# A change to a kernel

A Trainium2 kernel in Tile. Each change is traced through the code before it is run; then its result is given, and at the end why.

## The inputs

From the reference program:

~~~python
D_MODEL = 1024
BATCH = 1
SEQ = 512
DEPTH = 2
CHUNK = 64
POOL_WIDTH = D_MODEL // 2
POOL_WINDOWS = (2, 4, 8, 16)
N_POOL_GROUPS = len(POOL_WINDOWS)
POOL_GROUP = POOL_WIDTH // N_POOL_GROUPS
SB_WIDTH = D_MODEL - POOL_WIDTH
SB_HEAD_DIM = 64
SB_HEADS = SB_WIDTH // SB_HEAD_DIM
Q_BLOCK = 128
IN_WIDTH = POOL_WIDTH + 3 * SB_WIDTH
D_FF = 2816
N_EXPERTS = 8
TOP_K = 2
EXPERT_FF = 2816
MOE_BLOCK = 256
N_DENSE = (DEPTH + 1) // 2
N_MOE = DEPTH // 2
DN_ALPHA = (2 * DEPTH) ** 0.25
DN_BETA = (8 * DEPTH) ** -0.25
LN_EPS = 1e-5
kernel_name = "hymba_pool_stickbreak_deepnorm_moe"
_drawn_inputs = setup_inputs
def setup_inputs(seed: int = 0) -> dict:
    key = jax.random.key(seed)
    ks = jax.random.split(key, 24)
    f32 = jnp.float32
    nrm = lambda k, shape, s: jax.random.normal(k, shape, f32) * s
    x = jax.random.normal(ks[0], (BATCH, SEQ, D_MODEL), f32)
    ln_in_g = 1.0 + nrm(ks[1], (D_MODEL,), 0.02)
    ln_in_b = nrm(ks[2], (D_MODEL,), 0.02)
    w_in = nrm(ks[3], (DEPTH, D_MODEL, IN_WIDTH), D_MODEL ** -0.5)
    w_in = w_in.at[:, :, POOL_WIDTH + 2 * SB_WIDTH:].multiply(DN_BETA)
    pool_w = nrm(ks[4], (DEPTH, N_POOL_GROUPS, POOL_GROUP, POOL_GROUP), POOL_GROUP ** -0.5)
    pool_scale = 1.0 + nrm(ks[5], (DEPTH, POOL_WIDTH), 0.1)
    w_out = nrm(ks[6], (DEPTH, D_MODEL, D_MODEL), D_MODEL ** -0.5) * DN_BETA
    ln1_g = 1.0 + nrm(ks[7], (DEPTH, D_MODEL), 0.02)
    ln1_b = nrm(ks[8], (DEPTH, D_MODEL), 0.02)
    ffn_wg = nrm(ks[9], (N_DENSE, D_MODEL, D_FF), D_MODEL ** -0.5)
    ffn_wu = nrm(ks[10], (N_DENSE, D_MODEL, D_FF), D_MODEL ** -0.5)
    ffn_wd = nrm(ks[11], (N_DENSE, D_FF, D_MODEL), D_FF ** -0.5) * DN_BETA
    moe_router = nrm(ks[12], (N_MOE, D_MODEL, N_EXPERTS), D_MODEL ** -0.5)
    moe_wg = nrm(ks[13], (N_MOE, N_EXPERTS, D_MODEL, EXPERT_FF), D_MODEL ** -0.5)
    moe_wu = nrm(ks[14], (N_MOE, N_EXPERTS, D_MODEL, EXPERT_FF), D_MODEL ** -0.5)
    moe_wd = nrm(ks[15], (N_MOE, N_EXPERTS, EXPERT_FF, D_MODEL), EXPERT_FF ** -0.5) * DN_BETA
    ln2_g = 1.0 + nrm(ks[16], (DEPTH, D_MODEL), 0.02)
    ln2_b = nrm(ks[17], (DEPTH, D_MODEL), 0.02)
    return {"x": x, "ln_in_g": ln_in_g, "ln_in_b": ln_in_b, "w_in": w_in, "pool_w": pool_w,
            "pool_scale": pool_scale, "w_out": w_out, "ln1_g": ln1_g, "ln1_b": ln1_b,
            "ffn_wg": ffn_wg, "ffn_wu": ffn_wu, "ffn_wd": ffn_wd, "moe_router": moe_router,
            "moe_wg": moe_wg, "moe_wu": moe_wu, "moe_wd": moe_wd, "ln2_g": ln2_g, "ln2_b": ln2_b}
def setup_inputs(seed=0):
    import zlib
    import numpy as np
    out = dict(_drawn_inputs(seed))
    spreads = {}
    factors = {}
    for name, (base, spread) in spreads.items():
        noise = np.random.default_rng([zlib.crc32(name.encode()), seed]).standard_normal(out[name].shape)
        drawn = base * np.exp(spread * noise) if base else spread * noise
        out[name] = __import__('jax').numpy.asarray(drawn.astype(out[name].dtype))
    for name, factor in factors.items():
        out[name] = (out[name] * factor).astype(out[name].dtype)
    return out
~~~

## The kernel

This version passes the check below. Parts that the changes do not touch are left out, as marked.

~~~python
from contextlib import ExitStack
import concourse.bass as bass
from concourse import mybir
from concourse.masks import make_identity
F32 = mybir.dt.float32
F32R = mybir.dt.float32r
F16 = mybir.dt.float16
BF16 = mybir.dt.bfloat16
I32 = mybir.dt.int32
U32 = mybir.dt.uint32
AF = mybir.ActivationFunctionType
ALU = mybir.AluOpType
AX = mybir.AxisListType
PSUM = mybir.MemoryType.PSUM if hasattr(mybir, "MemoryType") else bass.MemoryType.PSUM
DRAM = bass.MemoryType.DRAM
P = 128
D = 1024
S = 512
NT = S // P
KD = D // P
DEPTH = 2
# ... lines 22 to 24 left out
FF = 2816
NF = FF // P
NE = 8
ALPHA = (2 * DEPTH) ** 0.25
EPS = 1e-5
WS = 256.0
# ... lines 31 to 39 stand in the diff
HALVES = ((slice(512, W), (1, 3, 2)), (slice(0, 512), (0,)))
class Trunk:
    def __init__(self, tc, a):
        self.tc, self.nc, self.a = tc, tc.nc, a
    def constants(self, cp, fp):
        nc = self.nc
        self.ident = cp.tile([P, P], F32, name="ident")
        make_identity(nc, self.ident)
        ones = fp.tile([P, P], F32, name="ones")
        nc.gpsimd.memset(ones, -1.0)
        self.nones = cp.tile([P, P], F32R, name="nones")
# ... lines 51 to 56 left out
        self.ones16 = cp.tile([P, P], BF16, name="ones16")
        nc.gpsimd.memset(self.ones16, 1.0)
        self.before16 = cp.tile([P, P], BF16, name="before16")
        nc.gpsimd.affine_select(out=self.before16, in_=self.ones16, pattern=[[1, P]], base=0,
                                channel_multiplier=-1, compare_op=ALU.is_gt, fill=0.0)
        self.mhalf = cp.tile([P, 1], F32, name="mhalf")
        nc.vector.memset(self.mhalf, -0.5)
        self.rcnt = cp.tile([P, 16], F32, name="rcnt")
        for t in range(16):
            nc.gpsimd.memset(self.rcnt[:, t:t + 1], 1.0 / (t + 1))
        it = cp.tile([P, NE], I32, name="it")
# ... lines 68 to 73 stand in the diff
        ph = mp.tile([P, 4 * P], F32R, name="pw_h")
        nc.vector.tensor_copy(ph, raw)
        pl = mp.tile([P, 4 * P], F32R, name="pw_l")
        nc.vector.tensor_tensor(pl, raw, ph.bitcast(F32), op=ALU.subtract)
        ps = mp.tile([P, 4], F32, name="pw_s")
        nc.scalar.dma_start(ps, self.a["pool_scale"][l])
# ... lines 80 to 86 stand in the diff
    def split(self, raw, n):
        wh = self.wp.tile([P, 2048], F32R, tag="wh", name="wh")
        wl = self.wp.tile([P, 2048], F32R, tag="wl", name="wl")
        for c in range(0, n, 512):
            c = slice(c, min(c + 512, n))
            self.two(wh[:, c], wl[:, c], raw[:, c])
        return wh, wl
    def split16(self, raw, n):
        wh = self.wp.tile([P, 2048], F32R, tag="wh", name="wh")
        self.nc.scalar.activation(wh[:, :n], raw[:, :n], AF.Copy, scale=WS)
        wl = self.wp.tile([P, 2048], F16, tag="wl", name="wl16")
        self.nc.vector.scalar_tensor_tensor(wl[:, :n], raw[:, :n], WS, wh.bitcast(F32)[:, :n], op0=ALU.mult,
                                            op1=ALU.subtract)
        return wh, wl
    def unit(self, src, n=2048):
        return self.ahead.pop(0) if self.ahead else self.split(self.load(src, n), n)
# ... lines 103 to 109 stand in the diff
        gt = pool.tile([P, D], F32, tag=tag or "ln_g", name="gt", bufs=bufs)
        eng.dma_start(gt, g.to_broadcast([P, D]))
        bt = pool.tile([P, D], F32, tag=tag or "ln_b", name="bt", bufs=bufs)
        eng.dma_start(bt, b.to_broadcast([P, D]))
        return gt, bt
    def ln_stats(self, src, st, i):
        self.nc.vector.bn_stats(st[:, i, :], src[:, i * 512:(i + 1) * 512])
    def ln_tile(self, src, dst, gt, bt, st=None):
        nc, sp = self.nc, self.sp
        if st is None:
            st = sp.tile([P, 2, 6], F32, tag="st", name="st")
            self.ln_stats(src, st, 0)
        self.ln_stats(src, st, 1)
        mv = sp.tile([P, 2], F32, tag="mv", name="mv")
        nc.vector.bn_aggr(mv, st)
        ve = sp.tile([P, 1], F32, tag="ve", name="ve")
        nc.vector.tensor_scalar(ve, mv[:, 1:2], EPS, None, op0=ALU.add)
        rs = sp.tile([P, 1], F32, tag="rs", name="rs")
        nc.gpsimd.tensor_tensor(rs, ve, self.mhalf, op=ALU.pow)
        lo, hi = slice(0, 512), slice(512, D)
        nm = sp.tile([P, 1], F32, tag="nm", name="nm")
        nc.vector.tensor_scalar(nm, mv[:, 0:1], rs, -1.0, op0=ALU.mult, op1=ALU.mult)
        nc.scalar.activation(dst[:, hi], src[:, hi], AF.Identity, scale=rs, bias=nm)
        nc.vector.scalar_tensor_tensor(dst[:, lo], src[:, lo], mv[:, 0:1], gt[:, lo], op0=ALU.subtract, op1=ALU.mult)
        nc.vector.scalar_tensor_tensor(dst[:, lo], dst[:, lo], rs, bt[:, lo], op0=ALU.mult, op1=ALU.add)
        nc.gpsimd.tensor_tensor(dst[:, hi], dst[:, hi], gt[:, hi], op=ALU.mult)
        nc.gpsimd.tensor_tensor(dst[:, hi], dst[:, hi], bt[:, hi], op=ALU.add)
# ... lines 137 to 142 left out
            ps = pool.tile([P, 512], F32, tag="acc", name="tr")
# ... lines 144 to 147 left out
    def tok_major(self, ps, hs, w, tt, ks=range(KD)):
        mm = self.nc.tensor.matmul
        hh, hl = hs
        wh, wl = (t.rearrange("p (k c) -> p k c", c=256) for t in w)
        ts = slice(tt * P, (tt + 1) * P)
# ... lines 153 to 156 left out
    def chan_major(self, ps, hs, w, sub, ts=slice(0, S)):
        mm = self.nc.tensor.matmul
        hh, hl = hs
        wh, wl = (t.rearrange("p (k c) -> p k c", c=256)[:, :, sub * P:(sub + 1) * P] for t in w)
# ... lines 161 to 164 left out
    def two(self, h, l, src, scale=1.0):
        nc = self.nc
        nc.scalar.activation(h, src, AF.Copy, scale=scale)
        if scale == 1.0:
            nc.vector.tensor_tensor(l, src, h.bitcast(F32), op=ALU.subtract)
        else:
            nc.vector.scalar_tensor_tensor(l, src, scale, h.bitcast(F32), op0=ALU.mult, op1=ALU.subtract)
# ... lines 172 to 189 left out
        dh = self.bp.tile([P, S], F32R, tag="pr", name="pdh", bufs=4)
        dl = self.bp.tile([P, S], F32R, tag="pr", name="pdl", bufs=4)
# ... lines 192 to 198 left out
        ps = self.pa.tile([P, 512], F32, tag="acc", name="pool_ps")
# ... lines 200 to 204 left out
        nc, mm = self.nc, self.nc.tensor.matmul
# ... lines 206 to 234 left out
        nc, mm = self.nc, self.nc.tensor.matmul
# ... lines 236 to 252 left out
        nc, mm = self.nc, self.nc.tensor.matmul
# ... lines 254 to 257 left out
        o = self.pa.tile([P, 512], F32, tag="acc", name="o_ps")
# ... lines 259 to 265 left out
    def mixer(self, l, h, hs):
# ... lines 267 to 269 left out
        ctx = ExitStack()
# ... lines 271 to 281 left out
                ps = self.pa.tile([P, 512], F32, tag="acc", name="v_ps")
# ... lines 283 to 289 left out
                ps = self.pa.tile([P, 512], F32, tag="acc", name="qk_ps")
# ... lines 291 to 295 left out
        def pool(n):
            w = self.unit(win[6 + n])
            for s in range(2):
                ps = self.pa.tile([P, 512], F32, tag="acc", name="u_ps")
                self.chan_major(ps, hs, w, s)
                g = 2 * n + s
                maps.append((g, self.pool_group(g, ps, cat)))
# ... lines 303 to 305 left out
        zt, at = {}, {}
# ... lines 307 to 314 left out
            ps = self.pa.tile([P, 512], F32, tag="acc", name="mix_ps")
# ... lines 316 to 353 left out
        pt = self.pctx.enter_context(tc.tile_pool(name=f"pt{l}", bufs=6, space=PSUM))
        self.a2ctx = ExitStack()
        self.hp2 = self.a2ctx.enter_context(tc.tile_pool(name=f"act2{l}", bufs=1))
        with tc.tile_pool(name=f"ln1{l}", bufs=1) as lp:
            gt, bt = self.ln_params(lp, a["ln1_g"][l:l + 1], a["ln1_b"][l:l + 1])
            st = [lp.tile([P, 2, 6], F32, name=f"st{tt}") for tt in range(NT)]
            for n in range(2):
                for tt in range(NT):
                    w_out(n, late, tt, False)
                    if n == 1:
                        self.ln_stats(h[:, tt, :], st[tt], 0)
            hs = self.act_tiles(self.hp2)
            for n in (2, 3):
# ... lines 367 to 372 stand in the diff
                self.ln_tile(h[:, tt, :], h[:, tt, :], gt, bt, st[tt])
                if tt:
                    self.transpose_tile(hs, h[:, tt - 1, :], tt - 1, pt)
            self.todo = {NT - 1: lambda pool: self.transpose_tile(hs, h[:, NT - 1, :], NT - 1, pool)}
        self.pctx.close()
        return hs
    def ready(self, tt, pool):
# ... lines 380 to 386 stand in the diff
            hid = {}
            def act(f, g, u, sl):
                n = sl.stop - sl.start
                sg = dp.tile([P, S], F32, tag="sg", name="sg", bufs=2)
                nc.scalar.activation(sg[:, :n], g[:, :n], AF.Silu)
                nc.vector.tensor_tensor(sg[:, :n], sg[:, :n], u[:, :n], op=ALU.mult)
                self.two(hid[f][0][:, sl], hid[f][1][:, sl], sg[:, :n])
            def gu(f, w, sl=slice(0, S)):
                if f not in hid:
                    hid[f] = [dp.tile([P, S], F32R, tag=t, name=t, bufs=9) for t in ("th", "tl")]
                ps = [pd.tile([P, 512], F32, tag="acc", name=f"gu{s}") for s in range(2)]
# ... lines 398 to 403 left out
            def down(t, q, w, tt):
                f0, f1 = THIRDS[t]
                wh, wl = (x.rearrange("p (k c) -> p k c", c=256) for x in w)
                c = slice(q * 256, (q + 1) * 256)
                ts = slice(tt * P, (tt + 1) * P)
                ps = pd.tile([P, 512], F32, tag="acc", name="d_ps")
                for f in range(f0, f1):
                    for n, (x, v) in enumerate(((0, wh), (0, wl), (1, wh))):
                        nc.tensor.matmul(ps[:, :256], hid[f][x][:, ts], v[:, f - f0, :], start=(f == f0 and n == 0),
                                         stop=(f == f1 - 1 and n == 2))
                if t == 0:
                    nc.vector.scalar_tensor_tensor(h[:, tt, c], h[:, tt, c], ALPHA, ps[:, :256], op0=ALU.mult,
                                                   op1=ALU.add)
                else:
                    nc.vector.tensor_tensor(h[:, tt, c], h[:, tt, c], ps[:, :256], op=ALU.add)
            w2 = [self.unit(a["ffn_gu"][f]) for f in range(2)]
            for sl in (slice(0, S // 2), slice(S // 2, S)):
                for f in range(2):
                    gu(f, w2[f], sl)
                    self.ready(NT - 1, pd)
            done = 2
            for t, (f0, f1) in enumerate(THIRDS):
# ... lines 426 to 432 stand in the diff
                        for tt in range(NT):
                            down(t, q, w, tt)
            hs = self.act_tiles(self.hp)
            st = [dp.tile([P, 2, 6], F32, name=f"st{tt}") for tt in range(NT)]
            for q in range(2):
                w = down_w(2, q)
                for tt in range(NT):
                    down(2, q, w, tt)
                    if q == 1:
                        self.ln_stats(h[:, tt, :], st[tt], 0)
            ws = [down_w(2, q) for q in (2, 3)]
            self.prefetch(a["w_in"][1, 0])
            for tt in range(NT):
                for q in (2, 3):
                    down(2, q, ws[q - 2], tt)
                self.ln_tile(h[:, tt, :], h[:, tt, :], gt, bt, st[tt])
                if tt:
# ... lines 450 to 532 stand in the diff
                pp = pr.tile([P, NE], F32, tag="pos", name="pos")
# ... lines 534 to 558 stand in the diff
            sh = 1
            while sh < M:
                nx = rp.tile([P, M], F32, tag="pref", name="pref", bufs=2)
# ... lines 562 to 600 stand in the diff
            ps = self.py.tile([P, 512], F32, tag="tr", name="xt_ps")
            for k in (k0, k0 + 1):
                for b in range(2):
                    o = (k - k0) * N0 + b * HB
                    nc.tensor.transpose(ps[:, o:o + HB], xr[:, b, k * P:(k + 1) * P], self.ident[:HB, :HB])
            src = ps[:, :2 * N0].rearrange("p (k c) -> p k c", k=2)
            ks = slice(k0, k0 + 2)
            nc.scalar.activation(xT[:, ks, 0, :], src, AF.Copy, scale=XS)
            nc.vector.scalar_tensor_tensor(xT[:, ks, 1, :], src, XS, xT[:, ks, 0, :].bitcast(F32), op0=ALU.mult,
# ... lines 610 to 619 stand in the diff
        wh, wl = (t.rearrange("p (k c) -> p k c", c=256) for t in self.unit16(src))
        ps = self.pg.tile([P, 2, 512], F32, tag="gu", name="gu")
        for s in range(2):
            c = slice(s * P, (s + 1) * P)
            for k in range(KD):
                mm(ps[:, s, :2 * N0], wh[:, k, c], xT[:, k].rearrange("p a n -> p (a n)"), start=(k == 0), stop=False,
                   skip_group_check=True)
            for k in range(KD):
                mm(ps[:, s, :N0], wl[:, k, c], x16[:, k, :], start=False, stop=(k == KD - 1), skip_group_check=True)
        gu = ep.tile([P, 2, N0], F32, tag="gus", name="gus", bufs=2)
        nc.vector.tensor_reduce(gu, ps[:, :, :2 * N0].rearrange("p s (a n) -> p s n a", a=2), op=ALU.add, axis=AX.X)
        sg = ep.tile([P, N0], F32, tag="sg", name="sg", bufs=2)
# ... lines 632 to 647 stand in the diff
                n = f1 - f0
                w = self.unit16(wd[q][:, f0 * 256:f1 * 256], n * 256)
                wh, wl = (t.rearrange("p (k c) -> p k c", c=256) for t in w)
                for s in range(2):
                    c = slice(s * P, (s + 1) * P)
                    for f in range(f0, f1):
                        mm(acc[s][:, :2 * N0], wh[:, f - f0, c], hid[f][0].rearrange("p a n -> p (a n)"),
                           start=(f == 0), stop=False, skip_group_check=True)
# ... lines 656 to 683 stand in the diff
            nc.sync.dma_start(h[:, 0, :], a["x"][0:P, :])
            hs = self.act_tiles(self.hp)
            with tc.tile_pool(name="first", bufs=1) as fp:
                gt, bt = self.ln_params(fp, a["ln_in_g"], a["ln_in_b"], eng=nc.sync)
                for tt in range(1, NT):
                    nc.sync.dma_start(h[:, tt, :], a["x"][tt * P:(tt + 1) * P, :])
                self.constants(cp, fp)
# ... lines 691 to 704 stand in the diff
                self.a2ctx.close()
                self.hctx.close()
            for l in range(DEPTH):
                hs = self.mixer(l, h, hs)
# ... lines 709 to 720 stand in the diff
    def cols(w, units):
        return c(np.stack([w.reshape(KD, P, -1)[:, :, u].transpose(1, 0, 2).reshape(P, -1) for u in units]))
    r = np.arange
    w_in = np.asarray(i["w_in"])
    units = [r(1536, 1792), r(1792, 2048)]
    units += [np.concatenate([r(512 + P * p, 640 + P * p), r(1024 + P * p, 1152 + P * p)]) for p in range(4)]
    units += [r(0, 256), r(256, 512)]
    def gate_up(g, u):
        g, u = (np.asarray(t).reshape(-1, KD, P, NF, P) for t in (g, u))
        return c(np.stack([g, u], axis=4).transpose(0, 3, 2, 1, 4, 5).reshape(-1, NF, P, 2048))
    def down(w):
        return c(np.asarray(w).reshape(-1, NF, P, 4, 256).transpose(0, 3, 2, 1, 4).reshape(-1, 4, P, NF * 256))
# ... lines 733 to 761 left out
~~~

## The check

Each version is built for the chip and then run in the instruction-level simulator with its race detector on. The run must end, and the outputs must be finite and agree with the reference within bounds. A version can fail by a data race, a semaphore race, a deadlock, NaN or inf, wrong values, a read of memory that it has not written, or a refusal by the build. The simulator fills memory that was never written with NaN and refuses most reads of bytes that still belong to an earlier tile. Tile gives a tile its slot at its first write; tiles of one tag take their slots in the order in which the code first writes them, while other ready work may be reordered; a deadlock over slots is found when the kernel is built. The race detector takes semaphore waits and drains, with what follows from them, as order. Queue order serves between TensorE's matmuls and transposes, except in the row-tile case below; on another engine it does not order a compute instruction's write after an earlier compute instruction's read, whatever the distance. It also counts as data races, when nothing orders them, two engines on one PSUM bank and 32-partition quadrant, reads included; two matmuls from different row tiles of one tiling mode into one bank and quadrant; and two Pool instructions in which different Q7 cores both read or both write the same 16 partitions, the cores being counted from each operand's start partition. A wait on an engine's compute instruction covers its earlier compute instructions. Most reads of SBUF or PSUM bytes last written under another tensor's name are refused, padding included.

## Change 1, to the kernel above

~~~diff
--- before.py
+++ after.py
@@ -31,9 +31,9 @@
 XS = 1.0 / 256.0
 N0 = 144
 HB = N0 // 2
-NCHUNK = -(-S // N0)
-ROWS = NCHUNK * N0
-NOVF = 1024 // (N0 + 1)
+NC = -(-S // N0) - 1
+NOVF = 2 * S // (N0 + 1)
+YROWS = (NE - 1) * N0
 THIRDS = ((0, 8), (8, 15), (15, 22))
 ZOFF = (0, 512, 1024, 896)
 W = 1280
@@ -68,6 +68,22 @@
         nc.gpsimd.iota(it, pattern=[[1, NE]], base=0, channel_multiplier=0)
         self.iota8 = cp.tile([P, NE], F32, name="iota8")
         nc.vector.tensor_copy(self.iota8, it)
+        self.ident16 = cp.tile([P, P], F16, name="ident16")
+        nc.vector.tensor_copy(self.ident16, self.ident)
+        it = fp.tile([P, N0], I32, name="itj")
+        nc.gpsimd.iota(it, pattern=[[1, N0]], base=0, channel_multiplier=0)
+        self.iotaj = cp.tile([P, N0], F32, name="iotaj")
+        nc.vector.tensor_copy(self.iotaj, it)
+        it = fp.tile([P, NT], I32, name="itt")
+        nc.gpsimd.iota(it, pattern=[[P, NT]], base=0, channel_multiplier=1)
+        self.tok16 = cp.tile([P, NT], F16, name="tok16")
+        nc.vector.tensor_copy(self.tok16, it)
+        raw = fp.tile([P, KD * NE], F32, name="r_raw")
+        nc.scalar.dma_start(raw, self.a["moe_router"])
+        self.rt = cp.tile([P, KD, 2 * NE], F32R, name="rt")
+        r3 = raw.rearrange("p (k e) -> p k e", e=NE)
+        nc.vector.tensor_copy(self.rt[:, :, :NE], r3)
+        nc.vector.tensor_tensor(self.rt[:, :, NE:], r3, self.rt[:, :, :NE].bitcast(F32), op=ALU.subtract)
     def pool_params(self, l, mp):
         nc = self.nc
         raw = self.load(self.a["pool_w"][l], 4 * P)[:, :4 * P]
@@ -80,7 +96,7 @@
         return ph, pl, ps
     def load(self, src, n):
         self.n_raw += 1
-        pool = self.rps[0 if self.n_raw % 7 < 2 else -1]
+        pool = self.rps[0 if self.n_raw % 6 < 2 else -1]
         raw = pool.tile([P, 2048], F32, tag="raw", name="raw")
         self.nc.sync.dma_start(raw[:, :n], src)
         return raw
@@ -103,7 +119,7 @@
     def prefetch(self, src, n=2048):
         self.ahead.append(self.split(self.load(src, n), n))
     def unit16(self, src, n=2048):
-        return self.split16(self.load(src, n), n)
+        return self.ahead16.pop(0) if self.ahead16 else self.split16(self.load(src, n), n)
     def ln_params(self, pool, g, b, tag=None, bufs=1, eng=None):
         nc = self.nc
         eng = eng or nc.scalar
@@ -367,6 +383,8 @@
                 wu[n] = self.unit(a["w_out"][l, n])
             if l == 0:
                 self.prefetch(a["ffn_gu"][0])
+            else:
+                self.ahead16.append(self.unit16(a["moe_gu"][0, 0]))
             for tt in range(NT):
                 for n in (2, 3):
                     w_out(n, range(KD), tt, True)
@@ -380,7 +398,7 @@
         for t in sorted(self.todo):
             if t <= tt:
                 self.todo.pop(t)(pool)
-    def dense(self, h, hs, g2, b2, fill):
+    def dense(self, h, hs, g2, b2):
         nc, tc, a = self.nc, self.tc, self.a
         with tc.tile_pool(name="dense", bufs=1) as dp, tc.tile_pool(name="pd", bufs=8, space=PSUM) as pd:
             gt, bt = self.ln_params(dp, g2, b2)
@@ -426,7 +444,6 @@
                 while done < min(f1 + 1, NF):
                     gu(done, self.unit(a["ffn_gu"][done]))
                     done += 1
-                    fill(dp, 2)
                 if t < 2:
                     for q in range(4):
                         w = down_w(t, q)
@@ -450,83 +467,142 @@
                     self.transpose_tile(hs, h[:, tt - 1, :], tt - 1, pd)
             self.todo = {NT - 1: lambda pool: self.transpose_tile(hs, h[:, NT - 1, :], NT - 1, pool)}
         return hs
-    def moe(self, h, hs, X, out, g2, b2):
-        nc, tc, a, kp = self.nc, self.tc, self.a, self.cp
-        gates = kp.tile([P, NT, 2], F32, name="gates")
-        rows = kp.tile([P, NT, 2], I32, name="rows")
-        table = kp.tile([P, 2, 8], I32, name="table")
-        n_ovf = kp.tile([P, 1], I32, name="n_ovf")
-        self.route(h, hs, X, gates, rows, table, n_ovf)
+    def moe(self, h, hs, out, g2, b2):
+        nc, tc, a = self.nc, self.tc, self.a
+        kp = self.ctx.enter_context(tc.tile_pool(name="rv", bufs=1, side="right"))
+        R = self.rv = {}
+        for name, shape, dt in (("gates", [P, NT, 2], F32), ("oh", [P, NT, 2, NE], F32), ("pos", [P, NT, 2], F32),
+                                ("posm", [P, NT, NE], F32), ("ef", [P, NT, 2], F32), ("rows", [P, NT, 2], I32), ("table", [P, 2, 8], F32),
+                                ("n_ovf", [P, 1], I32), ("tab_e", [P, 8], I32), ("slots", [HB, NE, 2], I32),
+                                ("gate8", [P, NT, NE], F32), ("g7", [P, NT], F32), ("put", [HB, 2, S], F32R)):
+            R[name] = kp.tile(shape, dt, name=f"r_{name}")
+        self.route(h, hs)
         self.a2ctx.close()
         self.hctx.close()
         with tc.tile_pool(name="ex", bufs=1) as self.ep, \
-                tc.tile_pool(name="raw_b", bufs=5) as rb, \
+                tc.tile_pool(name="raw_b", bufs=4) as rb, \
                 tc.tile_pool(name="pg", bufs=2, space=PSUM) as self.pg, \
                 tc.tile_pool(name="py", bufs=2, space=PSUM) as self.py:
-            self.rps, self.n_raw = [self.rps[0], rb], -1
-            self.experts([(a["moe_gu"][e], a["moe_wd"][e], X[e * ROWS:e * ROWS + N0]) for e in range(NE)])
-            n = nc.values_load(n_ovf[0:1, 0:1], min_val=0, max_val=NOVF)
+            self.rps, self.n_raw = [self.rps[0], rb], 1
+            Y = self.Y
+            def store(e):
+                return lambda q, ys: nc.sync.dma_start(
+                    Y[e * N0:(e + 1) * N0, q * 256:(q + 1) * 256].rearrange("(b p) d -> p b d", p=HB), ys)
+            last = NE - 1
+            gather = lambda e: self.gather([R["slots"][:, e, b:b + 1] for b in range(2)])
+            xs, hid = gather(0), {}
+            for e in range(NE):
+                for f in range(len(hid), NF):
+                    hid[f] = self.gate_up(a["moe_gu"][e, f], xs)
+                done, hid = hid, {}
+                if e < last:
+                    xs = gather(e + 1)
+                    hid[0] = self.gate_up(a["moe_gu"][e + 1, 0], xs)
+                    self.down(a["moe_wd"][e], done, store(e))
+                if e == last - 1:
+                    self.collect(h, g2, b2)
+            self.down(a["moe_wd"][last], done, self.adder(h, R["put"], R["g7"]))
+            n = nc.values_load(R["n_ovf"][0:1, 0:1], min_val=0, max_val=NOVF)
             with tc.For_i(0, n) as i:
-                eng = [mybir.EngineType.SP]
-                e = nc.values_load(table[0:1, 0, bass.ds(i, 1)], engines=eng, min_val=0, max_val=NE - 1)
-                r = nc.values_load(table[0:1, 1, bass.ds(i, 1)], engines=eng, min_val=0, max_val=NE * ROWS - N0)
-                self.experts([(a["moe_gu"][bass.ds(e, 1)].rearrange("a f p c -> (a f) p c"),
-                               a["moe_wd"][bass.ds(e, 1)].rearrange("a q p c -> (a q) p c"), X[bass.ds(r, N0)])])
-        with tc.tile_pool(name="fin", bufs=1) as fp:
-            gt, bt = self.ln_params(fp, g2, b2)
+                self.overflow(i, h)
             for tt in range(NT):
-                ys = []
-                for s in range(2):
-                    y = fp.tile([P, D], F32, tag=f"y{s}", name="yg", bufs=NT)
-                    nc.gpsimd.indirect_dma_start(
-                        out=y, out_offset=None, in_=X,
-                        in_offset=bass.IndirectOffsetOnAxis(ap=rows[:, tt, s:s + 1], axis=0),
-                        bounds_check=NE * ROWS - 1, oob_is_err=False)
-                    ys.append(y)
-                f = fp.tile([P, D], F32, tag="yf", name="yf", bufs=NT)
-                nc.scalar.activation(f, ys[0], AF.Copy, scale=gates[:, tt, 0:1])
-                nc.vector.scalar_tensor_tensor(f, ys[1], gates[:, tt, 1:2], f, op0=ALU.mult, op1=ALU.add)
-                nc.vector.scalar_tensor_tensor(f, h[:, tt, :], ALPHA, f, op0=ALU.mult, op1=ALU.add)
-                self.ln_tile(f, f, gt, bt)
-                nc.sync.dma_start(out[tt * P:(tt + 1) * P, :], f)
-    def route(self, h, hs, X, gates, rows, table, n_ovf):
-        nc, tc, a = self.nc, self.tc, self.a
+                self.ln_tile(h[:, tt, :], h[:, tt, :], *self.ln2)
+                nc.sync.dma_start(out[tt * P:(tt + 1) * P, :], h[:, tt, :])
+    def overflow(self, i, h):
+        nc, ep, a, R = self.nc, self.ep, self.a, self.rv
+        cur = ep.tile([P, 2], F32, name="cur")
+        nc.vector.tensor_copy(cur, R["table"][:, :, bass.ds(i, 1)].rearrange("p a b -> p (a b)"))
+        me = ep.tile([P, NE], F32, name="me")
+        nc.vector.tensor_scalar(me, self.iota8, cur[:, 0:1], None, op0=ALU.is_equal)
+        pe = ep.tile([P, NT, NE], F32, tag="pe", name="pe")
+        nc.vector.tensor_tensor(pe, R["posm"], me[:, None, :].to_broadcast([P, NT, NE]), op=ALU.mult)
+        sel = ep.tile([P, NT], F32, name="sel")
+        nc.vector.tensor_reduce(sel, pe, op=ALU.add, axis=AX.X)
+        nc.vector.tensor_scalar(sel, sel, cur[:, 1:2], None, op0=ALU.subtract)
+        gate = ep.tile([P, NT], F32, name="gate")
+        nc.vector.tensor_tensor(pe, R["gate8"], me[:, None, :].to_broadcast([P, NT, NE]), op=ALU.mult)
+        nc.vector.tensor_reduce(gate, pe, op=ALU.add, axis=AX.X)
+        ps = self.py.tile([P, 512], F32, tag="tr", name="ov_ps")
+        for tt in range(NT):
+            hot = ep.tile([P, N0], F16, tag="hot", name="hot", bufs=1)
+            nc.vector.tensor_scalar(hot, self.iotaj, sel[:, tt:tt + 1], None, op0=ALU.is_equal)
+            pt = self.py.tile([P, 512], F32, tag="tr", name="put_ps")
+            for b in range(2):
+                bs = slice(b * HB, (b + 1) * HB)
+                nc.tensor.matmul(ps[:HB, b:b + 1], hot[:, bs], self.tok16[:, tt:tt + 1],
+                                 start=(tt == 0 and b == 0), stop=(tt == NT - 1), skip_group_check=True)
+                nc.tensor.matmul(pt[:HB, b * P:(b + 1) * P], hot[:, bs], self.ident16, start=True, stop=True)
+            nc.scalar.activation(R["put"][:, :, tt * P:(tt + 1) * P],
+                                 pt[:HB, :2 * P].rearrange("p (b t) -> p b t", b=2), AF.Copy)
+        idx = ep.tile([HB, 2], I32, name="idx")
+        nc.vector.tensor_copy(idx, ps[:HB, :2])
+        xs = self.gather([idx[:, b:b + 1] for b in range(2)])
+        e = nc.values_load(R["tab_e"][0:1, bass.ds(i, 1)], engines=[mybir.EngineType.SP], min_val=0, max_val=NE - 1)
+        gu = a["moe_gu"][bass.ds(e, 1)].rearrange("a f p c -> (a f) p c")
+        wd = a["moe_wd"][bass.ds(e, 1)].rearrange("a q p c -> (a q) p c")
+        hid = {f: self.gate_up(gu[f], xs) for f in range(NF)}
+        self.down(wd, hid, self.adder(h, R["put"], gate))
+    def collect(self, h, g2, b2):
+        nc, ep, R = self.nc, self.ep, self.rv
+        gb = ep.tile([P, 2, D], F32, tag="xT", name="gb", bufs=2)
+        nc.scalar.dma_start(gb[:, 0, :], g2.to_broadcast([P, D]))
+        nc.scalar.dma_start(gb[:, 1, :], b2.to_broadcast([P, D]))
+        self.ln2 = gb[:, 0, :], gb[:, 1, :]
+        for tt in range(NT):
+            yg = ep.tile([P, 2, D], F32, tag="xr", name="yg", bufs=1)
+            y = [yg[:, s, :] for s in range(2)]
+            for s, t in enumerate(y):
+                nc.gpsimd.indirect_dma_start(
+                    out=t, out_offset=None, in_=self.Y,
+                    in_offset=bass.IndirectOffsetOnAxis(ap=R["rows"][:, tt, s:s + 1], axis=0),
+                    bounds_check=YROWS - 1, oob_is_err=False)
+                nc.scalar.activation(t, t, AF.Copy, scale=R["gates"][:, tt, s:s + 1])
+            nc.scalar.activation(h[:, tt, :], h[:, tt, :], AF.Copy, scale=ALPHA)
+            nc.gpsimd.tensor_tensor(y[0], y[0], y[1], op=ALU.add)
+            nc.gpsimd.tensor_tensor(h[:, tt, :], h[:, tt, :], y[0], op=ALU.add)
+    def adder(self, h, put, gate):
+        nc, ep, mm = self.nc, self.ep, self.nc.tensor.matmul
+        def add(q, ys):
+            c = slice(q * 256, (q + 1) * 256)
+            y2 = [ep.tile([HB, 2, 256], F32R, tag=f"y2{i}", name="y2", bufs=1) for i in range(2)]
+            self.two(*y2, ys)
+            for tt in range(NT):
+                ps = self.pg.tile([P, 2, 512], F32, tag="gu", name="add_ps")[:, 0, :256]
+                n = 0
+                for b in range(2):
+                    for y in y2:
+                        mm(ps, put[:, b, tt * P:(tt + 1) * P], y[:, b, :], start=(n == 0), stop=(n == 3))
+                        n += 1
+                nc.vector.scalar_tensor_tensor(h[:, tt, c], ps, gate[:, tt:tt + 1], h[:, tt, c], op0=ALU.mult,
+                                               op1=ALU.add)
+        return add
+    def route(self, h, hs):
+        nc, tc, R = self.nc, self.tc, self.rv
         mm = nc.tensor.matmul
         with tc.tile_pool(name="route", bufs=1) as rp, \
                 tc.tile_pool(name="pr", bufs=2, space=PSUM) as pr:
-            raw = rp.tile([P, KD * NE], F32, name="r_raw")
-            nc.scalar.dma_start(raw, a["moe_router"])
-            rt = rp.tile([P, KD, 2 * NE], F32R, name="rt")
-            r3 = raw.rearrange("p (k e) -> p k e", e=NE)
-            nc.vector.tensor_copy(rt[:, :, :NE], r3)
-            nc.vector.tensor_tensor(rt[:, :, NE:], r3, rt[:, :, :NE].bitcast(F32), op=ALU.subtract)
             chosen = rp.tile([P, NT, NE], BF16, name="chosen")
+            slots = pr.tile([P, NE, 2], F32, name="slots", bufs=1)
             hh, hl = hs
             for tt in range(NT):
                 ts = slice(tt * P, (tt + 1) * P)
                 if tt == NT - 1:
                     self.ready(tt, pr)
+                nc.sync.dma_start(self.H[ts, :], h[:, tt, :])
                 ps = pr.tile([P, 3 * NE], F32, tag="lg", name="lg")
                 for k in range(KD):
-                    mm(ps[:, :2 * NE], hh[:, k, ts], rt[:, k, :], start=(k == 0), stop=(k == KD - 1))
+                    mm(ps[:, :2 * NE], hh[:, k, ts], self.rt[:, k, :], start=(k == 0), stop=(k == KD - 1))
                 for k in range(KD):
-                    mm(ps[:, 2 * NE:], hl[:, k, ts], rt[:, k, :NE], start=(k == 0), stop=(k == KD - 1))
+                    mm(ps[:, 2 * NE:], hl[:, k, ts], self.rt[:, k, :NE], start=(k == 0), stop=(k == KD - 1))
                 lg = rp.tile([P, NE], F32, tag="lgs", name="lgs", bufs=2)
                 nc.vector.tensor_reduce(lg, ps.rearrange("p (a e) -> p e a", a=3), op=ALU.add, axis=AX.X)
-                top = rp.tile([P, 8], F32, tag="top", name="top", bufs=2)
+                top = rp.tile([P, 8], F32, tag="top", name="top", bufs=4)
                 nc.vector.max(out=top, in_=lg)
                 ix = rp.tile([P, 8], U32, tag="ix", name="ix", bufs=2)
                 nc.vector.max_index(out=ix, in_max=top, in_values=lg)
-                ef = rp.tile([P, 2], F32, tag="ef", name="ef", bufs=2)
+                ef = R["ef"][:, tt, :]
                 nc.vector.tensor_copy(ef, ix[:, :2])
-                ex = rp.tile([P, 2], F32, tag="ex", name="ex", bufs=2)
-                nc.vector.tensor_scalar(ex, top[:, :2], top[:, 0:1], None, op0=ALU.subtract)
-                nc.scalar.activation(ex, ex, AF.Exp)
-                sm = rp.tile([P, 1], F32, tag="sm", name="sm", bufs=2)
-                nc.vector.tensor_tensor(sm, ex[:, 0:1], ex[:, 1:2], op=ALU.add)
-                nc.vector.reciprocal(sm, sm)
-                nc.vector.tensor_scalar(gates[:, tt, :], ex, sm, None, op0=ALU.mult)
-                oh = rp.tile([P, 2, NE], F32, tag="oh", name="oh", bufs=2)
+                oh = R["oh"][:, tt]
                 for s in range(2):
                     nc.vector.tensor_scalar(oh[:, s, :], self.iota8, ef[:, s:s + 1], None, op0=ALU.is_equal)
                 nc.vector.tensor_tensor(chosen[:, tt, :], oh[:, 0, :], oh[:, 1, :], op=ALU.add)
@@ -534,25 +610,41 @@
                 mm(pp, self.before16, chosen[:, tt, :], start=True, stop=(tt == 0))
                 for t2 in range(tt):
                     mm(pp, self.ones16, chosen[:, t2, :], start=False, stop=(t2 == tt - 1))
-                rf = rp.tile([P, 2], F32, tag="rf", name="rf", bufs=2)
+                pm = R["posm"][:, tt, :]
+                nc.vector.scalar_tensor_tensor(pm, pp, 1.0, chosen[:, tt, :], op0=ALU.add, op1=ALU.mult)
+                nc.vector.tensor_scalar(pm, pm, -1.0, None, op0=ALU.add)
+                hot = rp.tile([P, NE, N0], F16, tag="hot", name="hot", bufs=2)
+                for es in ((slice(0, 1), slice(1, NE)) if tt == NT - 1 else (slice(0, NE),)):
+                    n = es.stop - es.start
+                    nc.vector.tensor_tensor(hot[:, es, :], self.iotaj[:, None, :].to_broadcast([P, n, N0]),
+                                            pm[:, es].unsqueeze(2).to_broadcast([P, n, N0]), op=ALU.is_equal)
+                    for e in range(es.start, es.stop):
+                        for b in range(2):
+                            mm(slots[:HB, e, b:b + 1], hot[:, e, b * HB:(b + 1) * HB], self.tok16[:, tt:tt + 1],
+                               start=(tt == 0 and e == 0 and b == 0), stop=(tt == NT - 1), skip_group_check=True)
+                    if tt == NT - 1:
+                        nc.vector.tensor_copy(R["slots"][:, es, :], slots[:HB, es, :])
+                pt = pr.tile([P, 2, P], F32, tag="put", name="put", bufs=1)
+                for b in range(2):
+                    mm(pt[:HB, b, :], hot[:, NE - 1, b * HB:(b + 1) * HB], self.ident16, start=True, stop=True)
+                nc.scalar.activation(R["put"][:, :, ts], pt[:HB], AF.Copy)
+                ex = rp.tile([P, 2], F32, tag="ex", name="ex", bufs=2)
+                nc.vector.tensor_scalar(ex, top[:, :2], top[:, 0:1], None, op0=ALU.subtract)
+                nc.scalar.activation(ex, ex, AF.Exp)
+                sm = rp.tile([P, 1], F32, tag="sm", name="sm", bufs=2)
+                nc.vector.tensor_tensor(sm, ex[:, 0:1], ex[:, 1:2], op=ALU.add)
+                nc.vector.reciprocal(sm, sm)
+                nc.vector.tensor_scalar(R["gates"][:, tt, :], ex, sm, None, op0=ALU.mult)
                 pq = rp.tile([P, 2, NE], F32, tag="pq", name="pq", bufs=2)
-                for s in range(2):
-                    nc.vector.tensor_tensor(pq[:, s, :], oh[:, s, :], pp, op=ALU.mult)
-                nc.vector.tensor_reduce(rf, pq, op=ALU.add, axis=AX.X)
-                nc.vector.scalar_tensor_tensor(rf, ef, float(ROWS), rf, op0=ALU.mult, op1=ALU.add)
-                nc.vector.tensor_copy(rows[:, tt, :], rf)
-                for s in range(2):
-                    nc.gpsimd.indirect_dma_start(
-                        out=X, out_offset=bass.IndirectOffsetOnAxis(ap=rows[:, tt, s:s + 1], axis=0),
-                        in_=h[:, tt, :], in_offset=None, bounds_check=NE * ROWS - 1, oob_is_err=False)
-            NC = NCHUNK - 1
+                nc.vector.tensor_tensor(pq, oh, pm[:, None, :].to_broadcast([P, 2, NE]), op=ALU.mult)
+                nc.vector.tensor_reduce(R["pos"][:, tt, :], pq, op=ALU.add, axis=AX.X)
             cnt = pr.tile([P, NE], F32, tag="pos", name="cnt")
             for t2 in range(NT):
                 mm(cnt, self.ones16, chosen[:, t2, :], start=(t2 == 0), stop=(t2 == NT - 1))
+            M = NE * NC
             val = rp.tile([P, NE, NC], F32, name="val")
             for k in range(NC):
                 nc.vector.tensor_scalar(val[:, :, k], cnt, float((k + 1) * N0), None, op0=ALU.is_gt)
-            M = NE * NC
             vf = val.rearrange("p e k -> p (e k)")
             acc = rp.tile([P, M], F32, tag="pref", name="pref", bufs=2)
             nc.vector.tensor_copy(acc, vf)
@@ -562,39 +654,49 @@
                 nc.vector.tensor_copy(nx[:, :sh], acc[:, :sh])
                 nc.vector.tensor_tensor(nx[:, sh:], acc[:, sh:], acc[:, :M - sh], op=ALU.add)
                 acc, sh = nx, 2 * sh
-            nc.vector.tensor_copy(n_ovf, acc[:, M - 1:M])
-            ii = rp.tile([P, 8, M], I32, name="ii")
-            nc.gpsimd.iota(ii, pattern=[[1, 8], [0, M]], base=1, channel_multiplier=0)
-            sel = rp.tile([P, 8, M], F32, name="sel")
-            nc.vector.tensor_copy(sel, ii)
+            nc.vector.tensor_copy(R["n_ovf"], acc[:, M - 1:M])
+            def const(shape, pattern, base):
+                n = len(shape) - 1
+                ti = rp.tile(shape, I32, tag=f"ci{n}", name="ci")
+                nc.gpsimd.iota(ti, pattern=pattern, base=base, channel_multiplier=0)
+                tf = rp.tile(shape, F32, tag=f"cf{n}", name="cf", bufs=2)
+                nc.vector.tensor_copy(tf, ti)
+                return tf
+            sel = const([P, 8, M], [[1, 8], [0, M]], 1)
             nc.vector.tensor_tensor(sel, sel, acc[:, None, :].to_broadcast([P, 8, M]), op=ALU.is_equal)
             nc.vector.tensor_tensor(sel, sel, vf[:, None, :].to_broadcast([P, 8, M]), op=ALU.mult)
-            for s, pat in ((0, [[0, 8], [1, NE], [0, NC]]), (1, [[0, 8], [ROWS, NE], [N0, NC]])):
-                vi = rp.tile([P, 8, M], I32, tag="vi", name="vi")
-                nc.gpsimd.iota(vi, pattern=pat, base=(0, N0)[s], channel_multiplier=0)
-                vv = rp.tile([P, 8, M], F32, tag="vv", name="vv")
-                nc.vector.tensor_copy(vv, vi)
+            for s, pat in ((0, [[0, 8], [1, NE], [0, NC]]), (1, [[0, 8], [0, NE], [N0, NC]])):
+                vv = const([P, 8, M], pat, (0, N0)[s])
                 nc.vector.tensor_tensor(vv, vv, sel, op=ALU.mult)
-                tf = rp.tile([P, 8], F32, tag="tf", name="tf")
-                nc.vector.tensor_reduce(tf, vv, op=ALU.add, axis=AX.X)
-                nc.vector.tensor_copy(table[:, s, :], tf)
-    def experts(self, jobs):
-        first = self.gather(jobs[0])
-        hids = {}
-        n = len(jobs)
-        xs = {0: first}
-        for j in range(n):
-            hid = hids.setdefault(j, {})
-            for f in range(len(hid), NF):
-                hid[f] = self.gate_up(jobs[j][0][f], xs[j])
-            if j + 1 < n:
-                xs[j + 1] = self.gather(jobs[j + 1])
-                hids[j + 1] = {0: self.gate_up(jobs[j + 1][0][0], xs[j + 1])}
-            self.down(jobs[j], hids.pop(j))
-    def gather(self, job):
+                nc.vector.tensor_reduce(R["table"][:, s, :], vv, op=ALU.add, axis=AX.X)
+            nc.vector.tensor_copy(R["tab_e"], R["table"][:, 0, :])
+            J = NT * 2
+            oh = R["oh"].rearrange("p t s e -> p (t s) e")
+            gts = R["gates"].rearrange("p t s -> p (t s)")
+            gx = rp.tile([P, NT, NE, 2], F32, name="gx")
+            nc.vector.tensor_tensor(gx.rearrange("p t e s -> p t s e"), R["oh"],
+                                    R["gates"].unsqueeze(3).to_broadcast([P, NT, 2, NE]), op=ALU.mult)
+            nc.vector.tensor_reduce(R["gate8"], gx, op=ALU.add, axis=AX.X)
+            nc.vector.tensor_copy(R["g7"], R["gate8"][:, :, NE - 1])
+            pos = R["pos"].rearrange("p t s -> p (t s)")
+            use = rp.tile([P, J], F32, name="use")
+            nc.vector.tensor_scalar(use, pos, float(N0), None, op0=ALU.is_lt)
+            tmp = rp.tile([P, J], F32, name="tmp")
+            nc.vector.tensor_scalar(tmp, oh[:, :, NE - 1], -1.0, 1.0, op0=ALU.mult, op1=ALU.add)
+            nc.vector.tensor_tensor(use, use, tmp, op=ALU.mult)
+            nc.vector.tensor_tensor(gts, gts, use, op=ALU.mult)
+            row = rp.tile([P, J], F32, name="row")
+            nc.vector.scalar_tensor_tensor(row, R["ef"].rearrange("p t s -> p (t s)"), float(N0), pos, op0=ALU.mult,
+                                           op1=ALU.add)
+            nc.vector.tensor_tensor(row, row, use, op=ALU.mult)
+            nc.vector.tensor_copy(R["rows"].rearrange("p t s -> p (t s)"), row)
+    def gather(self, idx):
         nc, ep = self.nc, self.ep
         xr = ep.tile([HB, 2, D], F32, tag="xr", name="xr", bufs=1)
-        nc.sync.dma_start(xr, job[2].rearrange("(b p) d -> p b d", p=HB))
+        for b in range(2):
+            nc.gpsimd.indirect_dma_start(out=xr[:, b, :], out_offset=None, in_=self.H,
+                                         in_offset=bass.IndirectOffsetOnAxis(ap=idx[b], axis=0),
+                                         bounds_check=S - 1, oob_is_err=False)
         xT = ep.tile([P, KD, 2, N0], F32R, tag="xT", name="xT", bufs=2)
         x16 = ep.tile([P, KD, N0], F16, tag="x16", name="x16", bufs=2)
         for k0 in range(0, KD, 2):
@@ -610,10 +712,6 @@
                                            op1=ALU.subtract)
             nc.scalar.activation(x16[:, ks, :], xT[:, ks, 0, :].bitcast(F32), AF.Copy)
         return xT, x16
-    def both(self, ps, wh, wl, x, x16, n):
-        mm = self.nc.tensor.matmul
-        for k in range(n):
-            mm(ps[:, :2 * N0], wh(k), x(k), start=(k == 0), stop=False, skip_group_check=True)
     def gate_up(self, src, x):
         nc, ep, mm = self.nc, self.ep, self.nc.tensor.matmul
         xT, x16 = x
@@ -632,16 +730,27 @@
         nc.scalar.activation(sg, gu[:, 0, :], AF.Silu)
         hf = ep.tile([P, N0], F32, tag="hf", name="hf", bufs=2)
         nc.vector.scalar_tensor_tensor(hf, sg, XS, gu[:, 1, :], op0=ALU.mult, op1=ALU.mult)
-        hT = ep.tile([P, 2, N0], F32R, tag="hT", name="hT", bufs=24)
-        h16 = ep.tile([P, N0], F16, tag="h16", name="h16", bufs=24)
+        hT = ep.tile([P, 2, N0], F32R, tag="hT", name="hT", bufs=23)
+        h16 = ep.tile([P, N0], F16, tag="h16", name="h16", bufs=23)
         nc.scalar.activation(hT[:, 0, :], hf, AF.Copy)
         nc.gpsimd.tensor_tensor(hT[:, 1, :], hf, hT[:, 0, :].bitcast(F32), op=ALU.subtract)
         nc.gpsimd.tensor_copy(h16, hf)
         return hT, h16
-    def down(self, job, hid):
+    def down(self, wd, hid, put):
         nc, ep, mm = self.nc, self.ep, self.nc.tensor.matmul
-        wd, Yd = job[1], job[2]
-        ysb = ep.tile([HB, 2, D], F32, tag="ysb", name="ysb", bufs=1)
+        def end(q, acc):
+            tr = self.py.tile([P, 512], F32, tag="tr", name="yt_ps")
+            for s in range(2):
+                yT = ep.tile([P, N0], F32, tag="yT", name="yT", bufs=2)
+                nc.vector.tensor_reduce(yT, acc[s][:, :2 * N0].rearrange("p (a n) -> p n a", a=2), op=ALU.add,
+                                        axis=AX.X)
+                for b in range(2):
+                    nc.tensor.transpose(tr[:HB, (2 * b + s) * P:(2 * b + s + 1) * P], yT[:, b * HB:(b + 1) * HB],
+                                        self.ident)
+            ys = ep.tile([HB, 2, 256], F32, tag="ys", name="ys", bufs=2)
+            nc.scalar.activation(ys, tr[:HB, :].rearrange("p (b c) -> p b c", b=2), AF.Copy)
+            put(q, ys)
+        prev = None
         for q in range(4):
             acc = [self.py.tile([P, 512], F32, tag="y", name=f"y{s}") for s in range(2)]
             for f0, f1 in THIRDS:
@@ -656,28 +765,20 @@
                     for f in range(f0, f1):
                         mm(acc[s][:, :N0], wl[:, f - f0, c], hid[f][1], start=False, stop=(f == NF - 1),
                            skip_group_check=True)
-            tr = self.py.tile([P, 512], F32, tag="tr", name="yt_ps")
-            for s in range(2):
-                yT = ep.tile([P, N0], F32, tag="yT", name="yT", bufs=2)
-                nc.vector.tensor_reduce(yT, acc[s][:, :2 * N0].rearrange("p (a n) -> p n a", a=2), op=ALU.add,
-                                        axis=AX.X)
-                for b in range(2):
-                    nc.tensor.transpose(tr[:HB, (2 * b + s) * P:(2 * b + s + 1) * P], yT[:, b * HB:(b + 1) * HB],
-                                        self.ident)
-            nc.scalar.activation(ysb[:, :, q * 256:(q + 1) * 256], tr[:HB, :].rearrange("p (b c) -> p b c", b=2),
-                                 AF.Copy)
-        nc.sync.dma_start(Yd.rearrange("(b p) d -> p b d", p=HB), ysb)
+            end(q, acc)
     def build(self, dump=None):
         nc, tc, a = self.nc, self.tc, self.a
         with ExitStack() as ctx:
+            self.ctx = ctx
             pool = lambda name, bufs, **k: ctx.enter_context(tc.tile_pool(name=name, bufs=bufs, **k))
             cp = self.cp = pool("const", 1)
             self.sp = pool("small", 2)
-            self.rps, self.n_raw, self.ahead = [pool("raw", 2)], 0, []
+            self.rps, self.n_raw, self.ahead, self.ahead16 = [pool("raw", 2)], 0, [], []
             self.wp = pool("split", 3)
             hpool = pool("h", 1)
             dram = pool("dram", 1, space=DRAM)
-            X = dram.tile([NE * ROWS, D], F32, name="X")
+            self.H = dram.tile([S, D], F32, name="H")
+            self.Y = dram.tile([YROWS, D], F32, name="Y")
             self.hctx = ExitStack()
             self.hp = self.hctx.enter_context(tc.tile_pool(name="act", bufs=1))
             h = hpool.tile([P, NT, D], F32, name="h")
@@ -691,14 +792,6 @@
                 for tt in range(NT):
                     self.ln_tile(h[:, tt, :], h[:, tt, :], gt, bt)
             self.todo = {tt: lambda pool, tt=tt: self.transpose_tile(hs, h[:, tt, :], tt, pool) for tt in range(NT)}
-            self.zeroed = 0
-            def fill(pool, n):
-                for _ in range(n):
-                    if self.zeroed < NE * ROWS:
-                        z = pool.tile([P, D], F32, tag="z", name="z", bufs=1)
-                        nc.gpsimd.memset(z, 0.0)
-                        nc.sync.dma_start(X[self.zeroed:self.zeroed + P], z)
-                        self.zeroed += P
             def show():
                 for tt in range(NT):
                     nc.sync.dma_start(a["out"][tt * P:(tt + 1) * P, :], h[:, tt, :])
@@ -709,12 +802,12 @@
                 if dump == f"mix{l}":
                     return show()
                 if l == 0:
-                    hs = self.dense(h, hs, a["ln2_g"][l:l + 1], a["ln2_b"][l:l + 1], fill)
+                    hs = self.dense(h, hs, a["ln2_g"][l:l + 1], a["ln2_b"][l:l + 1])
                     if dump == "ffn0":
                         return show()
                     self.a2ctx.close()
                 else:
-                    self.moe(h, hs, X, a["out"], a["ln2_g"][l:l + 1], a["ln2_b"][l:l + 1])
+                    self.moe(h, hs, a["out"], a["ln2_g"][l:l + 1], a["ln2_b"][l:l + 1])
 def pack(i):
     import numpy as np
     c = np.ascontiguousarray
~~~

### Trace

Step 1, the hunks in order.
- Constants: `NC` = 3, `NOVF` = 1024 // 145 = 7, `YROWS` = 7·144 = 1008; `NCHUNK` and `ROWS` go.
- `constants`: adds `ident16`, `iotaj`, `tok16`, `rt`, the last three with sources in `fp`.
- `load`: modulus 6. `unit16` may pop `ahead16`. `mixer` at l = 1 preloads `moe_gu[0, 0]`.
- `dense`: the zero filling goes.
- `moe`: pool `rv` on the right side, new loop, new `overflow`, `collect`, `adder`.
- `route`: writes h to `H`, builds `slots` and `put` by one-hot matmuls, recomputes rows and gates.
- `gather`: indirect reads of `H`. `down`: per-quarter `ys` and callback `put`. hT/h16 drop to 23 buffers. `build`: DRAM tiles `H` and `Y`.

Step 2, new constants. `itj` holds 0..143 and `itt` holds p + 128t ≤ 511; both are exact in their targets, since F16 is exact to 2048. `iotaj`, `tok16`, `ident16` and both halves of `rt` are fully written before use, and `rt` stays in the outermost pool.

Step 3, the preloaded unit. Could the `wh`/`wl` slots deadlock? At l = 1 `wu[2]` and `wu[3]` hold two of three, and the new unit takes the third, just as `prefetch` does at l = 0. No printed line splits another unit before `gate_up(a["moe_gu"][0, 0])`, whose `unit16` pops it. The list was empty at the append, so it really loads there. The content and order match.

Step 4, PSUM in `route`. Tags: lg 2, pos 2, slots 1, put 1, and `acc` (from `transpose_tile`) 2, eight banks in all. `self.pctx.close()` ran earlier in `mixer`, so exactly eight fit.

Step 5, `slots` accumulation. Only `tt == 0 and e == 0 and b == 0` has start. M = 72 clears three quadrants of the bank, so the other fifteen columns find clear bits at tt = 0 and overwrite; tt = 1..3 add. The Trainium skill's PSUM page allows exactly this: first_mm only on the first matmul, disjoint columns. At tt = 3 expert 0 is copied before experts 1..7 finish. Could VectorE read while TensorE writes that bank? Both accesses name one tile, and Tile serializes two engines on one bank within a tensor. The column being read has had all four additions. In `pt` the second start clears the first block's bits, but that block is already complete and keeps its data.

Step 6, values. `pm` = (pos + 1)·chosen − 1, hence −1 for unchosen tokens, which no `iotaj` equals. A vacant slot sums to token 0, so the gather reads row 0 of `H`: finite, within `S - 1`. `H` is written for all four tt before any gather, and Tile tracks that DRAM tile. `put[j, t]` is `hot` transposed, 0 or 1, written for all S columns.

Step 7, gates and rows. `gx` reads the gates before `gts` is multiplied by `use`, so `gate8` and `g7` keep the full gates. `use` is 0 for pos ≥ 144 or expert 7; the row becomes 0 and the gate 0. The largest row is 6·144 + 143 = 1007 = `YROWS - 1`. Row 0 of `Y` is expert 0's stored result, never unwritten. The `gx` operation has three free dimensions per operand, a view [t, s, e]; nothing there exceeds three.

Step 8, `const` slots. `cf2` has two buffers: sel, vv(0), vv(1), while sel lives through all. Slots come from a free pool, so vv(1) takes vv(0)'s after its reduce. No cycle.

Step 9, expert loop. For e = 0: gather(0), 22 hidden tiles, gather(1), one hidden tile of expert 1: 23 held, 23 buffers. `down` then frees 22. The middle trip e = 3 is the same. At e = 6, gather(7) and hidden 0 of expert 7 precede `down(6)`, then `collect`. At e = 7 f runs 1..21 and `done` goes to the adder. `xT` holds gather(6) and gather(7); `gb`, tag `xT`, needs the slot of gather(6), whose last reader is gate_up of expert 6, already issued. `gb` is 8192 bytes in a 9216-byte slot, and only its own written bytes are read. `yg` uses `xr` after gather(7)'s transposes, and both halves are written by indirect DMAs before ScalarE reads them.

Step 10, order at `Y` and h. All 28 stores of experts 0..6 precede `collect` in code and are tracked on `Y`. `collect` scales h by `ALPHA` after the `H` copies, then adds; the adder for expert 7 follows through h's dependencies. Its matmuls have K = 72, M = 128, N = 256, with F32R on both sides; put is 0/1, and the two-part `y2` keeps precision. `add_ps` uses a `gu` slot: pg 4 banks plus py 4, eight in all.

Step 11, `overflow`. `ps` holds one `tr` slot across four `pt` tiles. With two slots and a free pool, each `pt` reuses the other once ScalarE has evacuated it; no `pt` waits on `ps`. The columns of `ps` follow the step 5 rule. `sel` becomes pos − 144(k+1), or −1 − 144(k+1) for unchosen tokens, which match nothing; positions outside the block match nothing either. `gate` is the full gate of that expert, correct since the collected one was zeroed. The inner gather takes the one `xT` slot that `gb` does not hold. `"p a b -> p (a b)"` merges a one-element axis, strides 8 and 1; a single-element axis can be merged, though the builder's code for it is not printed. GpSimd's operands all start at partition 0 and none lies in PSUM.

Step 12, space in the expert phase. Per partition the ex pool goes from 79744 to about 78880 bytes, raw_b loses 8192, `rv` adds about 4960 and const 1376: a net decrease of roughly 2.7 KiB. `dense` loses the 4096-byte z. The mixer's total cannot be formed, and its growth is 1376 bytes. `side="right"` keeps `rv` clear of the closing of `a2ctx` and `hctx`; whether other pools use that argument stands in no printed line.

Step 13, weighing. No race, unwritten read or wrong index was found. The riskiest new access is the indirect read of `Y` in `collect`, closed by `nc.vector.tensor_tensor(row, row, use, op=ALU.mult)`, which keeps every index on a stored row. What remains is a builder refusal over a view or the mixer's space, or a slot cycle if allocation were not free. The forecast is a pass.

Verdict before the run: it passes the check (chance of passing: 75 in 100).

### Result

The version passed the check.

## Why change 1 passed

A near version deadlocked:

~~~text
DeadlockException: Deadlock detected!
Tile wh_7895 (needed by I-7802, BassTileLoopBlock from kernel.py::490) is waiting for a slot of tag 'wh' (without tag= or offset=, a tile's tag is its name) of pool 'split' (bufs=3); only 1 of that tag's slots is held (by wh_7067), but this control-flow block can't start until as many are free as its body uses.
If the tiles on a line above must be live at the same time, raise bufs= for their tag or give some of them another tag.
  line 875, in kernel: with tile.TileContext(nc) as tc:
~~~

From that version to this one (the hunks that bear on the fault; 12 others are left out):

~~~diff
--- before.py
+++ after.py
@@ -486,9 +485,4 @@
                 tc.tile_pool(name="py", bufs=2, space=PSUM) as self.py:
             self.rps, self.n_raw = [self.rps[0], rb], 1
-            n = nc.values_load(R["n_ovf"][0:1, 0:1], min_val=0, max_val=NOVF)
-            ahead, self.ahead16 = self.ahead16, []
-            with tc.For_i(0, n) as i:
-                self.overflow(i)
-            self.ahead16 = ahead
             Y = self.Y
             def store(e):
@@ -508,6 +502,12 @@
                 if e == last - 1:
                     self.collect(h, g2, b2)
-            self.finish(a["moe_wd"][last], done, h, out)
-    def overflow(self, i):
+            self.down(a["moe_wd"][last], done, self.adder(h, R["put"], R["g7"]))
+            n = nc.values_load(R["n_ovf"][0:1, 0:1], min_val=0, max_val=NOVF)
+            with tc.For_i(0, n) as i:
+                self.overflow(i, h)
+            for tt in range(NT):
+                self.ln_tile(h[:, tt, :], h[:, tt, :], *self.ln2)
+                nc.sync.dma_start(out[tt * P:(tt + 1) * P, :], h[:, tt, :])
+    def overflow(self, i, h):
         nc, ep, a, R = self.nc, self.ep, self.a, self.rv
         cur = ep.tile([P, 2], F32, name="cur")
~~~

The place most open to a break is the overflow loop meeting the preloaded unit. In `mixer`, `self.ahead16.append(self.unit16(a["moe_gu"][0, 0]))` keeps one of the three `wh` slots. The loop body calls `unit16` many times, so it uses all three.

The near version ran `with tc.For_i(0, n) as i:` before the experts. It saved the list with `ahead, self.ahead16 = self.ahead16, []` and restored it with `self.ahead16 = ahead`. The unit was therefore held across the loop, to be read by a later `gate_up`. The message fits: only `wh_7067`, likely that unit, holds a slot, and the block "can't start until as many are free as its body uses". The block waits for the slot, and the slot's reader comes after the block.

Here `xs, hid = gather(0), {}` and the expert loop come first. The first `gate_up` pops the unit, and `self.down(a["moe_wd"][last], done, self.adder(h, R["put"], R["g7"]))` ends all expert weight use before `For_i`. No split unit is live then. `gb` still holds one `xT` slot, but the body makes only one `gather`, and the other slot is free.

The rule comes from the message.

On a chip. No chip run of this version is shown, and a pass in the simulator leaves that open.

The trace in hindsight. Step 3 comes closest: it shows the third `wh` slot taken and the unit popped by the first `gate_up`. No step tests what the `For_i` body needs free at entry, which is what failed next door; step 11 touches it only for `xT` and `tr`.

Step 12 is false on space: "const 1376" omits `gates`, `rows`, `table` and `n_ovf`, which leave that pool (160 bytes padded). Net growth there is 1216, and the decrease is 2880 bytes, not "roughly 2.7 KiB".

The pass settles the doubts left on unseen builder code: the merged view in step 11, `side="right"` and the mixer's space in step 12, and the slot cycle in step 13.

To carry over. When a prefetched tile is kept across a Tile control-flow block, and the tiles that the block's body uses hold none of that tag's slots yet, count per tag the slots held at its entry against those its body uses: a holder that the body does not use, and whose reader cannot be reordered ahead of the block, deadlocks the build if it leaves fewer slots free than the body uses.
